# A change to a kernel

A Trainium2 kernel in raw Bass. Each change is traced through the code before it is run; then its result is given, and at the end why.

## The inputs

From the reference program:

~~~python
D_MODEL = 1024
BATCH = 1
SEQ = 1024
DEPTH = 1
GRID_W = 64
CTX_LEN = 256
CHUNK = 128
GMLP_HEADS = 4
GMLP_W = D_MODEL // 2
GMLP_DH = GMLP_W // GMLP_HEADS
MLSTM_HEADS = 4
MLSTM_W = D_MODEL // 2
MLSTM_DH = MLSTM_W // MLSTM_HEADS
D_MIX = GMLP_W + MLSTM_W
CONV_W = 3
N_EXPERTS = 16
EC_FACTOR = 2
D_EXPERT = 2 * D_MODEL
EPS = 1e-6
U_COL = 0
VG_COL = GMLP_W
Q_COL = 2 * GMLP_W
O_COL = Q_COL + MLSTM_W
K_COL = O_COL + MLSTM_W
PROJ_W = K_COL + 2 * MLSTM_W + 4 * MLSTM_HEADS
kernel_name = 'hybrid_gmlp_mlstm_expert_choice_dit_block'
_drawn_inputs = setup_inputs
def setup_inputs(seed: int = 0) -> dict:
    key = jax.random.key(seed)
    ks = jax.random.split(key, 22)
    nrm = lambda k, shape, s: jax.random.normal(k, shape, jnp.float32) * s
    f_bias = jnp.linspace(3.0, 6.0, MLSTM_HEADS, dtype=jnp.float32)
    return {
        'x': nrm(ks[0], (BATCH, SEQ, D_MODEL), 1.0),
        'c': nrm(ks[1], (BATCH, D_MODEL), 1.0),
        'ctx': nrm(ks[2], (BATCH, CTX_LEN, D_MODEL), 1.0),
        'c_ctx': nrm(ks[3], (D_MODEL,), 1.0),
        'w_mod': nrm(ks[4], (DEPTH, D_MODEL, 6 * D_MODEL), 0.5 * D_MODEL ** -0.5),
        'b_mod': nrm(ks[5], (DEPTH, 6 * D_MODEL), 0.02),
        'norm_mix_g': 1.0 + nrm(ks[6], (DEPTH, D_MODEL), 0.02),
        'w_in': nrm(ks[7], (DEPTH, D_MODEL, PROJ_W), D_MODEL ** -0.5),
        'conv_q': nrm(ks[8], (DEPTH, CONV_W, MLSTM_W), CONV_W ** -0.5),
        'conv_k': nrm(ks[9], (DEPTH, CONV_W, MLSTM_W), CONV_W ** -0.5),
        'b_igate': nrm(ks[10], (DEPTH, 2, MLSTM_HEADS), 0.1),
        'b_fgate': f_bias + nrm(ks[11], (DEPTH, 2, MLSTM_HEADS), 0.1),
        'gmlp_ws': nrm(ks[12], (DEPTH, GMLP_HEADS, CHUNK, CHUNK), CHUNK ** -0.5),
        'gmlp_bs': 1.0 + nrm(ks[13], (DEPTH, GMLP_HEADS, CHUNK), 0.02),
        'mlstm_norm_g': 1.0 + nrm(ks[14], (DEPTH, MLSTM_W), 0.02),
        'w_out': nrm(ks[15], (DEPTH, D_MIX, D_MODEL), D_MIX ** -0.5),
        'norm_ffn_g': 1.0 + nrm(ks[16], (DEPTH, D_MODEL), 0.02),
        'w_router': nrm(ks[17], (DEPTH, D_MODEL, N_EXPERTS), D_MODEL ** -0.5),
        'w_gate_e': nrm(ks[18], (DEPTH, N_EXPERTS, D_MODEL, D_EXPERT), D_MODEL ** -0.5),
        'w_up_e': nrm(ks[19], (DEPTH, N_EXPERTS, D_MODEL, D_EXPERT), D_MODEL ** -0.5),
        'w_down_e': nrm(ks[20], (DEPTH, N_EXPERTS, D_EXPERT, D_MODEL), D_EXPERT ** -0.5),
        'final_g': 1.0 + nrm(ks[21], (D_MODEL,), 0.02),
    }
def setup_inputs(seed=0):
    import zlib
    import numpy as np
    out = dict(_drawn_inputs(seed))
    spreads = {}
    factors = {'ctx': 16.374,
     'norm_mix_g': 7.75,
     'b_igate': 64.0,
     'gmlp_bs': 8.0,
     'mlstm_norm_g': 8.0,
     'norm_ffn_g': 8.0,
     'final_g': 7.372}
    for name, (base, spread) in spreads.items():
        noise = np.random.default_rng([zlib.crc32(name.encode()), seed]).standard_normal(out[name].shape)
        drawn = base * np.exp(spread * noise) if base else spread * noise
        out[name] = jnp.asarray(drawn.astype(out[name].dtype))
    for name, factor in factors.items():
        out[name] = (out[name] * factor).astype(out[name].dtype)
    return out
~~~

## The kernel

This version passes the check below. Parts that the changes do not touch are left out, as marked.

~~~python
import math
import concourse.bass as bass
from contextlib import ExitStack
from concourse import mybir
ALU = mybir.AluOpType
ACT = mybir.ActivationFunctionType
AX = mybir.AxisListType
F32 = mybir.dt.float32
F32R = mybir.dt.float32r
BF16 = mybir.dt.bfloat16
U32 = mybir.dt.uint32
P = 128
# ... lines 13 to 15 left out
def hybrid_block(nc, x, c, ctx, c_ctx, w_mod, b_mod, norm_mix_g, w_in, conv_q, conv_k, b_igate, b_fgate,
# ... lines 17 to 21 left out
    KT = D // P
    NT = T // P
    NTC = TC // P
    NE = w_router.shape[2]
    CAP = 2 * T // NE
    H = gmlp_ws.shape[1]
    W = H * P
# ... lines 29 to 42 left out
    MOD_A = 2 * D // W
# ... lines 44 to 77 left out
    with es:
        BASE = 16512
        KB = 1024
        SMALL, G2R, RA, HT, YG, KTR, VTR, QVR, YMR, TAIL, TOP = (
            0, 2816, 6912, 39680, 105216, 121600, 137984, 158624, 175008, 191392, 212856)
        HS, SR, KN, WK = HT, HT + 16 * KB, HT + 32 * KB, HT + 48 * KB
        def at(off, name, shape, dt=F32):
            return nc.alloc_sbuf_tensor_at(name, shape, dt, offset=BASE + off)
# ... lines 86 to 94 left out
        def sem(name):
            return es.enter_context(nc.semaphore(name))
        sm = region(SMALL, G2R)
        ident = sm("ident", [P, P])
        ones = sm("ones", [P, P])
        vcol = sm("vcol", [P, P])
        scol = sm("scol", [P, KT, 2])
        mod = sm("mod", [P, 2 * KT, 2])
        amix = sm("amix", [P, KT, 2])
        stat = sm("stat", [P, 4, 16])
        idx_f = sm("idx_f", [P, NE])
        idx_u = sm("idx_u", [P, NE], U32)
        gatec = sm("gatec", [P, NE])
        epsc = sm("epsc", [P, 1])
# ... lines 109 to 115 stand in the diff
        wsT = at(G2R, "wsT", [P, H, P])
        bsb = at(G2R + 2 * KB, "bsb", [P, H, P])
        bdm = at(G2R, "bdm", [P, H, P], F32R)
# ... lines 119 to 133 left out
        mrow = at(VTR + 8 * KB, "mrow", [P, MOD_A, W])
# ... lines 135 to 165 left out
        tl = region(TAIL, TOP)
# ... lines 167 to 169 left out
        knc = at(TAIL, "knc", [P, NTC, H, P])
        vwc = at(TAIL + 4 * KB, "vwc", [P, NTC, H, V1])
        sel = at(TAIL, "sel", [P, 2 * NT, P], F32R)
# ... lines 173 to 209 left out
        h2T = at(WK + 8 * KB, "h2T", [P, 2, KT, P])
# ... lines 211 to 215 left out
        ot = region(TAIL, TOP)
        wr = ot("wr", [P, KT, NE])
        aff = ot("aff", [P, NT // 2, 2, 32])
        eaff = ot("eaff", [P, NT, NE])
        srt = ot("srt", [P, 2, NT])
        affT = ot("affT", [64, T // 2])
        topv = ot("topv", [64, CAP])
        topi = ot("topi", [64, CAP], U32)
        topf = ot("topf", [64, 2, CAP])
        topc = ot("topc", [P, 2, 2, 32])
# ... lines 226 to 232 stand in the diff
        lgs = ot("lgs", [P, NT, NE])
        gained = at(TAIL + 9280, "gained", [P, D])
        squares = at(TAIL + 13408, "squares", [P, D])
# ... lines 236 to 253 left out
        ps = es.enter_context(nc.psum_tensor("ps", [P, 8, 512], F32))
# ... lines 255 to 268 left out
        selm_ready = sem("selm_ready")
# ... lines 270 to 284 left out
        vec_t = sem("vec_t")
# ... lines 286 to 294 left out
        gst_out = sem("gst_out")
        gl_in = sem("gl_in")
# ... lines 297 to 335 left out
        ym_ready = sem("ym_ready")
# ... lines 337 to 343 left out
        op_done = sem("op_done")
# ... lines 345 to 351 left out
        h2_c = sem("h2_c")
        rt_done = sem("rt_done")
# ... lines 354 to 371 left out
        hid_t = sem("hid_t")
        hidh_done = sem("hidh_done")
        hidl_done = sem("hidl_done")
# ... lines 375 to 381 stand in the diff
        tok_sum = sem("tok_sum")
        tok_sq = sem("tok_sq")
        tok_root = sem("tok_root")
# ... lines 385 to 388 left out
            def link(ins):
                n[0] += 1
                ins.then_inc(s, 1)
                eng.wait_ge(s, n[0])
# ... lines 393 to 413 left out
        NS = len(STEPS)
# ... lines 415 to 418 left out
        ORDER = [chunk(s) for s in range(NT, NS)]
        WO_TURN = [(0, 0), (0, 2), (1, 0), (1, 2), (0, 4), (0, 6), (1, 4), (1, 6)]
        ROOTS = [[slice(2, 6)], [slice(0, 2), slice(6, 8)]]
        assert sorted(ORDER[0:4]) == [2, 3, 4, 5]
        def obank(t):
            return 6 if t == 0 else 2 * (t % 2)
        def hbank(n):
            return 4 + n % 2 if n < 4 else 4
        def rbank(t):
            return 5 if t < NT - 1 else 4
        def fbank(e, r):
            return 6 if isinstance(e, int) and e == 0 and r == 1 else 7
        def col(kind, d, c0):
            a = "UWE".index(kind) * R64 + 32 * d + c0
            return cols[:, a:a + 8 * (H - 1) + 1:8]
        def ctx_col(d, n):
# ... lines 435 to 445 left out
        def _(pool):
            link = chain(pool, pool_step)
            def head_consts():
                link(pool.memset(ident[:], 0.0))
                link(pool.affine_select(out=ident[:], in_=ident[:], compare_op=ALU.not_equal, fill=1.0, base=0,
# ... lines 451 to 453 left out
                pool.tensor_copy(identb[:], ident[:])
# ... lines 455 to 519 left out
            pool.dma_start(wr[:], w_router[0].rearrange("(k p) n -> p k n", p=P)).then_inc(op_in, 16)
# ... lines 521 to 525 left out
            for t in range(NT):
# ... lines 527 to 530 left out
                pool.dma_start(x2[t % X2][:], xf[ORDER[t] * P:(ORDER[t] + 1) * P, :]).then_inc(x_in[XR + t % X2], 16)
# ... lines 532 to 546 left out
            def scatter(e):
                pool.wait_ge(yw_done, e + 1)
                pool.sem_inc(pool_turn, 1)
                pool.indirect_dma_start(
                    out=stream, out_offset=bass.IndirectOffsetOnAxis(ap=idx_e[:, 1:2], axis=0),
                    in_=yw[:, :], in_offset=None, compute_op=ALU.add).then_inc(added, 16)
# ... lines 553 to 576 left out
        def _(sp):
# ... lines 578 to 594 left out
            for n, t in enumerate((gi, gf)):
                for d in range(2):
                    r = n * 2 * H + d * H
                    sp.dma_start(ffn_in[r:r + H, :], t[32 * d:32 * d + H, TC:TA]).then_inc(gst_out, 16)
            sp.wait_ge(gst_out, 64)
            for n, t in enumerate((rI, rF)):
                src = ffn_in[n * 2 * H:(n + 1) * 2 * H, :].rearrange("r (c t) -> (r c) t", t=P)
                sp.dma_start(t[:], src).then_inc(gl_in, 16)
# ... lines 603 to 620 left out
            for m in range(EC):
                if m < ESLOT:
                    sp.wait_ge(op_done, NT + 1)
# ... lines 624 to 632 left out
            for t in range(NT):
                sp.dma_start(finv[:, t, :], stream[t * P:(t + 1) * P, :]).then_inc(fin_in[t], 16)
# ... lines 635 to 639 left out
        def _(act):
# ... lines 641 to 662 left out
            def norm_copy(t):
# ... lines 664 to 666 left out
                act.activation(dst, ps[:, tbank(t), :].rearrange("p (k t) -> p k t", k=hk), ACT.Copy).then_inc(xt_free_a, 1)
            def gates_high():
                act.wait_ge(gates_in, 8 * 16)
                act.activation(wgh[:], wgr[:], ACT.Copy).then_inc(hp_hi, 1)
            def piece_high(i):
                act.wait_ge(hp_in[i % 2], 16 * (i // 2 + 1))
                act.activation(hph[i % 2][:], hpr[i % 2][:], ACT.Copy).then_inc(hp_hi, 1)
# ... lines 674 to 680 left out
            for k in range(KT):
                act.wait_ge(h_mod, k + 1 if k < KT // 2 else k + 1 + KT // 2)
                act.activation(hTh[:, k], hTr[:, k], ACT.Copy).then_inc(h_hi, 1)
            act.wait_ge(h_mod, 2 * KT)
            act.activation(hch[:], hcr[:], ACT.Copy).then_inc(h_hi, 1)
            act.wait_ge(ws_t, 1)
            act.activation(wsT[:], ps[:, 6, :].rearrange("p (h q) -> p h q", h=H), ACT.Copy).then_inc(wsT_ready, 1)
# ... lines 688 to 745 left out
            for n in range(NTC + NT):
# ... lines 747 to 749 left out
                if n == 4:
# ... lines 751 to 756 left out
                    act.activation(xF[0:R64, :], rX[:], ACT.Copy).then_inc(row_act, 1)
                if n == 7:
                    act.wait_ge(row_dve, 5)
                    act.activation(xM[R64:P, :], tM[:], ACT.Copy)
                    act.activation(xF[R64:P, :], tX[:], ACT.Copy).then_inc(row_act, 1)
            for n in range(NTC):
                act.wait_ge(ckt_t, NTC)
                act.activation(knc[:, n], ps[:, 4 + n, :].rearrange("p (h d) -> p h d", h=H), ACT.Copy).then_inc(ckt_c, 1)
# ... lines 765 to 807 left out
            def out_high(i):
# ... lines 809 to 811 left out
                act.activation(woh[n][:, k:k + 2], wor[n][:, k:k + 2], ACT.Copy).then_inc(wo_hi, 1)
# ... lines 813 to 817 left out
            def head_scale(n):
                act.wait_ge(hscale_ready, n // 4 + 1)
                for h in range(H):
                    last = act.activation(hs[:, ORDER[n], h], hs[:, ORDER[n], h], ACT.Identity,
                                          scale=rsd[:, ORDER[n], h:h + 1], bias=mv[:, ORDER[n], h, 0:1])
                last.then_inc(hn_ready, 1)
            def gated_high(n):
                act.wait_ge(ym_ready, n + 1)
                act.activation(ymTh[ORDER[n]][:], ymT[:, :, ORDER[n] * P:(ORDER[n] + 1) * P], ACT.Copy).then_inc(ym_hi, 1)
            act.wait_ge(cols_ready, 1)
            for s in range(NS + 1):
                if s < NS:
# ... lines 830 to 838 left out
                    if s < NT:
                        act.wait_ge(qk_done, s + 1)
                        act.activation(sS[:, c0], ps[:, 1, :].rearrange("p (h t) -> p h t", h=H),
                                       ACT.Copy).then_inc(sk_c, 1)
                        act.wait_ge(kt_t, s + 1)
                        act.activation(kn[:, c0], ps[:, 0, :].rearrange("p (h d) -> p h d", h=H),
                                       ACT.Copy).then_inc(sk_c, 1)
# ... lines 846 to 853 left out
                if s > NT:
# ... lines 855 to 857 left out
                    for h in range(H):
                        last = act.activation(htmp[:, s % 2, h], num_view(h // 2, s - 1)[:, h % 2, 0:P], ACT.Copy,
                                              scale=den[:, (s - 1) % 2, 2, h:h + 1])
                    last.then_inc(h_scaled, 1)
                if 1 <= s <= H:
                    act.activation(ygTh[:, s - 1], ygT[:, s - 1], ACT.Copy).then_inc(yg_hi, 1)
# ... lines 864 to 876 left out
            gated_high(0)
            gated_high(1)
            head_scale(3)
            gated_high(2)
            head_roots(1)
            head_scale(4)
            gated_high(3)
            head_scale(5)
# ... lines 885 to 891 stand in the diff
            def stream_square(t):
                act.wait_ge(x2_ready, t + 1)
                act.dma_start(stream[ORDER[t] * P:(ORDER[t] + 1) * P, :], x2[t % X2][:]).then_inc(x2_out[t % X2], 16)
                if t >= 1:
                    act.wait_ge(ss2_ready, t)
                link(act.activation(squares[:], x2[t % X2][:], ACT.Square, accum_out=stat[:, 0, t:t + 1]))
                act.activation(stat[:, 1, t:t + 1], stat[:, 0, t:t + 1], ACT.Sqrt, bias=epsc[:],
                               scale=1.0 / D).then_inc(ss2_ready, 1)
            def features_out(t):
                act.wait_ge(h2_ready, t + 1)
                act.dma_start(ffn_in[ORDER[t] * P:(ORDER[t] + 1) * P, :], h2[:, t % 2, :]).then_inc(h2_out[t % 2], 16)
            for t in range(NT):
# ... lines 904 to 906 left out
                if t < 2:
                    head_scale(t + 6)
                    gated_high(t + 4)
                elif t == 2:
                    feature_copy(0)
                    feature_copy(1)
                elif t == 3:
                    feature_copy(2)
                if 3 <= t < 5:
                    gated_high(t + 3)
# ... lines 917 to 922 stand in the diff
            features_out(NT - 1)
            def features_high(e, r):
                act.wait_ge(xe_t, 2 * e + r + 1)
                hk = KT // 2
                act.activation(xeh[:, r * hk:(r + 1) * hk], ps[:, fbank(e, r), :].rearrange("p (k t) -> p k t", k=hk),
                               ACT.Copy).then_inc(xeh_done, 1)
            def split_high(e, m, first):
                if m % 2 == 0:
                    pm = m // 2
                    act.wait_ge(e_in[pm % ESLOT], e * (16 * EC // ESLOT) + 16 * (pm // ESLOT + 1))
                if not first or m >= 4:
# ... lines 934 to 940 stand in the diff
                act.activation(stat[:, 1, t:t + 1], stat[:, 0, t:t + 1], ACT.Sqrt, bias=epsc[:],
                               scale=1.0 / D).then_inc(froot_ready, 1)
            def expert(e, first, last):
                for m in range(2 * EC):
# ... lines 945 to 954 left out
                    if m % 4 == 1 and 9 <= m < 4 * GUC + 6:
                        q = (m - 9) // 4
                        act.wait_ge(hid_t, e * GUC + q + 1)
                        act.activation(hidh[:, 4 * q:4 * q + 4], ps[:, 4, :].rearrange("p (k t) -> p k t", k=4),
                                       ACT.Copy).then_inc(hidh_done, 1)
# ... lines 960 to 980 left out
        def _(pe):
            def mm(o, l, r, start, stop):
                return pe.matmul(o, l, r, start=start, stop=stop)
            def mm3(o, lh, ll, rh, rl, start, stop):
                mm(o, ll, rh, start, False)
                mm(o, lh, rl, False, False)
                return mm(o, lh, rh, False, stop)
            pe.wait_ge(consts_in, 1)
            pe.wait_ge(vecs_in, 16 * 7)
            pe.transpose(ps[:, 4, 0:NVEC], vecs[0:NVEC, :], ident[0:NVEC, 0:NVEC]).then_inc(vec_t, 1)
            def token_tile(t):
# ... lines 992 to 995 left out
                for k in range(KT):
                    last = pe.transpose(ps[:, tbank(t) + k // 4, k % 4 * P:(k % 4 + 1) * P],
                                        xs[t % XS][:, k * P:(k + 1) * P], ident[:])
                last.then_inc(xt_ready, 1)
            def mod_rows(n):
# ... lines 1001 to 1004 left out
                for k in range(KT):
                    r = 32 * (k % 4)
                    last = mm(ps[r:r + 2, 6 + n % 2, :], scol[:, k, :], moda[n][:, k, :], k < 4, k >= 4)
                last.then_inc(moda_done, 1)
            def mod_cols(n):
                pe.wait_ge(moda_c, n + 1)
# ... lines 1011 to 1017 stand in the diff
                    mm(ps[:, bank, 0:moving.shape[-1]], stationary, moving, True, True)
            for b in range(6, 8):
                for c in range(4):
                    mm(ps[:, b, c * P:(c + 1) * P], ident[:], ident[:], True, True)
# ... lines 1022 to 1046 left out
            for k in range(KT):
# ... lines 1048 to 1057 left out
                if k == 5:
                    pe.wait_ge(ws_in, 16)
                    pe.wait_ge(moda_ready, 4)
                    for h in range(H):
                        last = pe.transpose(ps[:, 6, h * P:(h + 1) * P], wsraw[:, h], ident[:])
# ... lines 1063 to 1071 left out
            def mod_reduce(i):
# ... lines 1073 to 1075 left out
                mm(ps[0:MOD_B, 7, :], onesel[:, i, :], macc[:, i % 2, :], i == 0, i == MOD_B - 1).then_inc(modb_done, 1)
            def chain_ends():
                pe.wait_ge(row_dve, 2)
                pe.wait_ge(wsT_ready, 1)
                pe.transpose(ps[0:1, 6, 0:R64], mxc[:, 0:1], ident[0:R64, 0:R64])
                pe.transpose(ps[0:1, 6, R64:2 * R64], mxc[:, 1:2], ident[0:R64, 0:R64])
                pe.transpose(ps[0:1, 6, 2 * R64:2 * R64 + ROWS], mcc[:, 0:1], ident[0:ROWS, 0:ROWS])
                pe.transpose(ps[0:1, 6, 2 * R64 + ROWS:2 * R64 + 2 * ROWS], mcc[:, 1:2],
                             ident[0:ROWS, 0:ROWS]).then_inc(row_pe, 1)
            def chain_back():
# ... lines 1086 to 1088 left out
                mm(ps[0:R64, 6, 400:401], mprow_n, ones[0:1, 0:1], True, True).then_inc(row_pe, 1)
# ... lines 1090 to 1147 left out
            for n in range(NT):
                if n >= 2:
                    pe.wait_ge(s_free, n - 1)
                for h in range(H):
                    last = mm(ps[:, 6 + n % 2, h * P:(h + 1) * P], vg[:, n, h * P:(h + 1) * P], wsT[:, h], True, True)
# ... lines 1153 to 1155 left out
            def front(s):
# ... lines 1157 to 1160 left out
                mm(ps[:, 2, :], identb[:], maskb[:, d].rearrange("p h t -> p (h t)"), True, False)
                mm(ps[:, 2, :], sel[:, NT * d + c0], bdm[:].rearrange("p h t -> p (h t)"), False, True).then_inc(m_done, 1)
                if s >= 1:
                    pe.wait_ge(qs_done, s)
                mm(ps[:, 3, :], sel[:, NT * d + c0], bdf[:].rearrange("p h t -> p (h t)"), True, True).then_inc(f_done, 1)
                if s < NT:
                    if s >= 1:
                        pe.wait_ge(sk_c, 2 * s - 1)
                    for h in range(H):
                        last = mm(ps[:, 1, h * P:(h + 1) * P], kT[:, h, a:b], qT[:, h, a:b], True, True)
# ... lines 1171 to 1173 left out
                    for h in range(H):
                        last = pe.transpose(ps[:, 0, h * P:(h + 1) * P], kT[:, h, a:b], ident[:])
                    last.then_inc(kt_t, 1)
            def back(s):
# ... lines 1178 to 1190 left out
                for h in range(H):
                    o = num_view(h // 2, s)[:, h % 2, :]
                    mm(o, et[:, s % 2, h], vt[:, NTC + c0, h], True, False)
                    last = mm(o, qs[:, s % 2, h], state[:, d, h], False, True)
# ... lines 1195 to 1201 left out
                for h in range(H):
                    last = mm(ps[:, 6 + h // 2, h % 2 * V1:(h % 2 + 1) * V1], kn[:, c0, h], vw[:, s % 2, h], True, True)
# ... lines 1204 to 1213 left out
                    front(s + 1)
                back(s)
            def head_turn(n):
                pe.wait_ge(hn_ready, n + 1)
                if n >= 2:
                    pe.wait_ge(ym_ready, n - 1 if n < 5 else n)
                for h in range(H):
                    last = pe.transpose(ps[:, hbank(n), h * P:(h + 1) * P], hs[:, ORDER[n], h], ident[:])
                last.then_inc(hn_t, 1)
            def out_product(t, n, k):
                a, b = ORDER[t] * P, (ORDER[t] + 1) * P
                if k < H:
                    yh, yl = ygTh[:, k, a:b], ygTl[:, k, a:b]
                else:
                    yh, yl = ymTh[ORDER[t]][:, k - H], ymTl[:, k - H, a:b]
# ... lines 1229 to 1236 left out
            def out_rest(t):
# ... lines 1238 to 1243 left out
                last.then_inc(op_done, 1)
            def out_part(t, n, ks):
                for k in ks:
                    last = out_product(t, n, k)
                return last
            def router_columns():
                pe.wait_ge(op_in, 16 * 8)
                pe.wait_ge(ym_ready, 4)
                pe.transpose(ps[:, 5, 256:256 + 3 * KT], vec3[:], ident[0:3 * KT, 0:3 * KT]).then_inc(vec_t, 1)
            def router_bias():
                pe.wait_ge(vcol_ready, 2)
                mm(ps[:, 5, 384:384 + NE], ones[:], brow[:], True, True).then_inc(vec_t, 1)
# ... lines 1256 to 1263 left out
            head_turn(0)
            head_turn(1)
            out_first(1, range(2, H))
            head_turn(2)
            head_turn(3)
# ... lines 1269 to 1271 left out
            head_turn(4)
            out_rest(2)
            head_turn(5)
            def to_features(t):
                pe.wait_ge(x2_ready, t + 1)
                if t >= 1:
                    pe.wait_ge(h2_c, t)
                else:
                    pe.wait_ge(op_free, 1)
                for k in range(KT):
                    last = pe.transpose(ps[:, 6 + k // 4, k % 4 * P:(k % 4 + 1) * P],
                                        x2[t % X2][:, k * P:(k + 1) * P], ident[:])
                last.then_inc(h2_t, 1)
            def route(t):
                if t == 0:
                    pe.wait_ge(vcol_ready, 3)
                if t < NT - 1:
# ... lines 1289 to 1300 stand in the diff
                half = out_part(t, 0, range(KT))
                if t == NT - 1:
                    half.then_inc(op_done, 1)
                if t == 3:
                    router_bias()
# ... lines 1306 to 1329 stand in the diff
            last.then_inc(aff_t, 1)
            pe.wait_ge(top_ready, 1)
            for i in range(2):
                last = pe.transpose(ps[:, 2, 64 * i:64 * (i + 1)], topf[:, i], ident[0:64, 0:64])
            last.then_inc(top_t, 1)
            def features(e, r):
# ... lines 1336 to 1341 left out
                for k in range(hk):
                    last = pe.transpose(ps[:, fbank(e, r), k * P:(k + 1) * P], xe[:, (r * hk + k) * P:(r * hk + k + 1) * P],
                                        ident[:])
                last.then_inc(xe_t, 1)
            def expert(e, first, last_one):
                for m in range(2 * EC):
# ... lines 1348 to 1351 left out
                    if pm < 2 * GUC:
# ... lines 1353 to 1357 left out
                        for kk in range(hk):
                            k = hf * hk + kk
                            w = whv[m % 4][:, kk * W:(kk + 1) * W]
                            mm(o, xeh[:, k], w, k == 0, False)
                            mm(o, xel[:, k], w, False, False)
                        pe.wait_ge(lo_done, e * (2 * EC) + m + 1)
                        for kk in range(hk):
                            k = hf * hk + kk
                            last = mm(o, xeh[:, k], wlv[m % 4][:, kk * W:(kk + 1) * W], False, k == KT - 1)
                    else:
# ... lines 1368 to 1372 left out
                        for kk in range(hk):
                            for n in range(2):
                                w = whv[m % 4][:, kk * D + n * W:kk * D + (n + 1) * W]
                                mm(ps[:, 5 + n, :], hidh[:, k0 + kk], w, k0 + kk == 0, False)
                                mm(ps[:, 5 + n, :], hidl[:, k0 + kk], w, False, False)
                        pe.wait_ge(lo_done, e * (2 * EC) + m + 1)
                        for kk in range(hk):
                            for n in range(2):
                                last = mm(ps[:, 5 + n, :], hidh[:, k0 + kk],
# ... lines 1382 to 1384 left out
                    if m % 4 == 1 and 5 <= m < 4 * GUC + 2:
# ... lines 1386 to 1389 left out
                        for k in range(4):
                            last = pe.transpose(ps[:, 4, k * P:(k + 1) * P], hid[:, q % 2, k * P:(k + 1) * P], ident[:])
# ... lines 1392 to 1404 left out
        def _(dve):
            link = chain(dve, dve_step)
            dve.wait_ge(vec_t, 1)
            dve.tensor_copy(vcol[:, 0:NVEC], ps[:, 4, 0:NVEC]).then_inc(vcol_ready, 1)
            def token_norm(t):
                dve.wait_ge(ss_ready, t + 1)
                link(dve.reciprocal(stat[:, 2, t:t + 1], stat[:, 1, t:t + 1]))
                dve.tensor_scalar(xs[t % XS][:], xs[t % XS][:], stat[:, 2, t:t + 1], None,
# ... lines 1413 to 1421 left out
            def mod_copy(n):
                dve.wait_ge(moda_done, n + 1)
                dve.tensor_copy(mrow[:, n, :], ps[:, 6 + n % 2, :]).then_inc(moda_c, 1)
            def mod_bias(n):
                nc4 = W // P
                a = MOD_ORDER[n] * nc4
                bias = vcol[:, VROW["b_mod"] + a:VROW["b_mod"] + a + nc4].unsqueeze(2).to_broadcast([P, nc4, 2])
                dve.wait_ge(moda_t, n + 1)
                link(dve.tensor_tensor(mod[:, a:a + nc4, :],
                                       ps[:, 6 + n % 2, 0:2 * nc4].rearrange("p (j c) -> p j c", c=2),
                                       bias, ALU.add))
                if a >= KT:
                    k = a - KT
                    mixg = vcol[:, VROW["mix_g"] + k:VROW["mix_g"] + k + nc4].unsqueeze(2).to_broadcast([P, nc4, 2])
                    link(dve.scalar_tensor_tensor(out=amix[:, k:k + nc4], in0=mod[:, a:a + nc4, :], scalar=1.0,
                                                  in1=mixg, op0=ALU.add, op1=ALU.mult))
# ... lines 1438 to 1440 left out
                dve.tensor_tensor(hpl[i % 2][:], hpr[i % 2][:], hph[i % 2][:].bitcast(F32),
                                  ALU.subtract).then_inc(hp_lo, 1)
            dve.wait_ge(consts_in, 1)
# ... lines 1444 to 1450 stand in the diff
                    gates_low()
                else:
                    {"t": token_norm, "e": token_copy, "r": mod_copy, "c": mod_bias}[what[0]](int(what[1:]))
            dve.wait_ge(xt_free_a, NTC + NT)
            dve.wait_ge(xt_free_v, NTC + NT)
            def h_shift(k):
                dve.tensor_scalar(hTr[:, k], hTr[:, k], amix[:, k, 0:1], mod[:, k, 0:1],
                                  ALU.mult, ALU.add).then_inc(h_mod, 1)
# ... lines 1459 to 1461 left out
            def hc_shift(k):
                dve.tensor_scalar(hcr[:, k], hcr[:, k], amix[:, k, 1:2], mod[:, k, 1:2],
                                  ALU.mult, ALU.add).then_inc(h_mod, 1)
# ... lines 1465 to 1490 left out
            def mod_partial(i):
                if i >= 2:
                    dve.wait_ge(modb_done, i - 1)
                for j in range(MBQ):
                    q = MBQ * i + j
                    dve.wait_ge(x_in[q % 3], 16 * (XS_TURNS[q % 3] + q // 3 + 1))
                    for r in range(2):
# ... lines 1498 to 1500 left out
                        else:
                            last = dve.scalar_tensor_tensor(out=macc[:, i % 2], in0=mbw[:, q % 3, r],
                                                            scalar=scol[:, k, 0:1], in1=macc[:, i % 2],
                                                            op0=ALU.mult, op1=ALU.add)
# ... lines 1505 to 1509 left out
            def conv(dst, src, n, g0, ct):
# ... lines 1511 to 1513 left out
                link(dve.scalar_tensor_tensor(out=dst, in0=src[:, 1:n + 1], scalar=tap(1), in1=dst,
                                              op0=ALU.mult, op1=ALU.add))
                return dve.scalar_tensor_tensor(out=dst, in0=src[:, 2:n + 2], scalar=tap(2), in1=dst,
                                                op0=ALU.mult, op1=ALU.add)
# ... lines 1518 to 1529 left out
            dve.wait_ge(gl_in, 32)
# ... lines 1531 to 1659 left out
            dve.tensor_tensor(macc[0:MOD_B, 0, :], ps[0:MOD_B, 7, :], macc[0:MOD_B, 0, :], ALU.add).then_inc(modb_ready, 1)
# ... lines 1661 to 1706 left out
            def add_head(s):
                c1 = chunk(s)
                dve.wait_ge(h_scaled, s - NT + 1)
                dve.tensor_tensor(hs[:, c1], hs[:, c1], htmp[:, (s + 1) % 2], ALU.add).then_inc(h_done, 1)
# ... lines 1711 to 1728 left out
            def head_gate(n):
                yv = ymT[:, :, ORDER[n] * P:(ORDER[n] + 1) * P]
                dve.wait_ge(hn_t, n + 1)
                dve.tensor_tensor(yv, yv, ps[:, hbank(n), :].rearrange("p (h t) -> p h t", h=H),
                                  ALU.mult).then_inc(ym_ready, 1)
            def gated_low(n):
                a, b = ORDER[n] * P, (ORDER[n] + 1) * P
                dve.wait_ge(ym_hi, n + 1)
                dve.tensor_tensor(ymTl[:, :, a:b], ymT[:, :, a:b], ymTh[ORDER[n]][:].bitcast(F32),
                                  ALU.subtract).then_inc(ym_lo, 1)
# ... lines 1739 to 1776 left out
            head_gate(0)
            head_gate(1)
            gated_low(0)
            gated_low(1)
            out_low(6)
            out_low(7)
            head_gate(2)
            for n in range(4, NT):
                head_stats(n)
            gated_low(2)
            head_gate(3)
            head_factors(1)
            def normed(t):
                dve.wait_ge(ss2_ready, t + 1)
                link(dve.reciprocal(stat[:, 2, ORDER[t]:ORDER[t] + 1], stat[:, 1, t:t + 1]))
                if t >= 2:
                    dve.wait_ge(h2_out[t % 2], 16 * (t // 2))
                link(dve.scalar_tensor_tensor(out=h2[:, t % 2], in0=x2[t % X2][:], scalar=stat[:, 2, ORDER[t]:ORDER[t] + 1],
# ... lines 1795 to 1797 left out
            def shifted(t):
                dve.tensor_tensor(h2[:, t % 2], h2[:, t % 2], b2row[:], ALU.add).then_inc(h2_ready, 1)
            dve.wait_ge(op_in, 16 * 8)
            link(dve.scalar_tensor_tensor(out=a2row[:], in0=a2row[:], scalar=1.0, in1=ffng[:], op0=ALU.add,
                                          op1=ALU.mult))
            gated_low(3)
            def router_weights():
# ... lines 1805 to 1815 stand in the diff
                link(dve.tensor_copy(crow[:], ps[:, 5, 384:384 + NE]))
                link(dve.tensor_tensor(lgs[:], ps[:, 5, 0:NT * NE].rearrange("p (n e) -> p n e", n=NT),
                                       stat[:, 2, 0:NT].unsqueeze(2).to_broadcast([P, NT, NE]), ALU.mult))
                link(dve.tensor_tensor(lgs[:], lgs[:], crow[:].unsqueeze(1).to_broadcast([P, NT, NE]), ALU.add))
            def stream_tile(t):
                c = [slice(0, D)] if t < NT - 1 else [slice(n * W, (n + 1) * W) for n in range(2)]
                for i, s in enumerate(c):
                    dve.wait_ge(op_done, t + 1 + i)
                    if t >= 1:
                        dve.wait_ge(x2_ready, t)
                    src = two(obank(t), obank(t) + 2)[:, s]
                    dve.tensor_tensor(gained[:, s], src, grow[:, s], ALU.mult).then_inc(op_free, 1)
                    dve.wait_ge(op_free, t + 1 + i)
# ... lines 1829 to 1834 stand in the diff
            head_gate(4)
            stream_tile(1)
            gated_low(4)
            normed(0)
            head_gate(5)
            stream_tile(2)
            normed(1)
            gated_low(5)
# ... lines 1843 to 1853 stand in the diff
                normed(t)
            dve.wait_ge(rt_done, NT)
            c7 = ORDER[NT - 1]
            link(dve.scalar_tensor_tensor(out=lgs[:, c7], in0=ps[:, 4, c7 * NE:(c7 + 1) * NE], scalar=stat[:, 2, c7:c7 + 1],
                                          in1=crow[:], op0=ALU.mult, op1=ALU.add))
            link(dve.tensor_reduce(srt[:, 0, :], lgs[:], AX.X, ALU.max))
            dve.tensor_tensor(eaff[:], lgs[:], srt[:, 0, :].unsqueeze(2).to_broadcast([P, NT, NE]),
                              ALU.subtract).then_inc(ex_arg, 1)
            dve.wait_ge(ex_done, 1)
            link(dve.tensor_reduce(srt[:, 1, :], eaff[:], AX.X, ALU.add))
            link(dve.reciprocal(srt[:, 1, :], srt[:, 1, :]))
            for q in range(2):
                n = slice(q * NT // 2, (q + 1) * NT // 2)
                last = dve.tensor_tensor(aff[:, :, q, 0:NE], eaff[:, n],
                                         srt[:, 1, n].unsqueeze(2).to_broadcast([P, NT // 2, NE]), ALU.mult)
# ... lines 1869 to 1883 left out
            link(dve.tensor_scalar(topf[32:64, 0], topf[32:64, 0], float(T // 2), None, ALU.add))
# ... lines 1885 to 1892 left out
            link(dve.tensor_tensor(idx_u[:], idx_f[:], ib, ALU.add))
# ... lines 1894 to 1972 left out
            for n in range(2):
                dve.tensor_tensor(tok[:, n * W:(n + 1) * W], tok[:, n * W:(n + 1) * W],
                                  yw[:, n * W:(n + 1) * W], ALU.add).then_inc(tok_sum, 1)
            dve.wait_ge(tok_sq, 2)
            dve.tensor_tensor(lastst[:, 1, 0:1], lastst[:, 0, 0:1], lastst[:, 0, 1:2], ALU.add).then_inc(tok_sq, 1)
# ... lines 1978 to 2004 left out
~~~

## The check

Each version is built for the chip and then run in the instruction-level simulator with its race detector on. The run must end, and the outputs must be finite and agree with the reference within bounds. A version can fail by a data race, a semaphore race, a deadlock, NaN or inf, wrong values, a read of memory that it has not written, or a refusal by the build. The simulator fills memory that was never written with NaN and refuses most reads of bytes that still belong to an earlier tile.

## Change 1, to the kernel above

~~~diff
--- before.py
+++ after.py
@@ -109,7 +109,7 @@
         floorc = sm("floorc", [P, 1])
         identb = sm("identb", [P, P], BF16)
         gbias = sm("gbias", [P, 1])
-        selm = sm("selm", [P, 2])
+        sel16 = sm("sel16", [P, NE])
         g2row = at(G2R, "g2row", [P, D])
         vecs = at(G2R, "vecs", [P, P])
         wsraw = at(G2R + 512, "wsraw", [P, H, P])
@@ -226,7 +226,8 @@
         topm = ot("topm", [P, NE])
         vec3 = ot("vec3", [3 * KT, P])
         cc = ot("cc", [P, 3, KT])
-        wra = ot("wra", [P, KT, NE])
+        wra = at(TAIL + 19104, "wra", [P, KT, 32])
+        part = at(TAIL + 20128, "part", [P, 2, P])
         wrb = ot("wrb", [P, KT, NE])
         brow = ot("brow", [P, NE])
         crow = ot("crow", [P, NE])
@@ -375,7 +376,10 @@
         yw_done = sem("yw_done")
         added = sem("added")
         gate_ready = sem("gate_ready")
-        fin_in = [sem(f"fin_in{i}") for i in range(NT)]
+        fin_in = [sem(f"fin_in{i}") for i in range(NT - 2)] + [gst_out, gl_in]
+        FIN_BASE = [0] * (NT - 2) + [64, 32]
+        rt_part = sem("rt_part")
+        rt_held = sem("rt_held")
         froot_ready = sem("froot_ready")
         fin_ready = sem("fin_ready")
         out_in = sem("out_in")
@@ -885,7 +889,7 @@
             def feature_copy(t):
                 act.wait_ge(h2_t, t + 1)
                 if t >= 2:
-                    act.wait_ge(rt_done, t - 1)
+                    act.wait_ge(rt_part, t - 1)
                 k0 = 0 if t < NT - 1 else H
                 act.activation(h2T[:, t % 2, k0:], two(6 if k0 == 0 else 7, 8).rearrange("p (k t) -> p k t", k=KT - k0),
                                ACT.Copy).then_inc(h2_c, 1)
@@ -917,6 +921,8 @@
                 if t >= 1:
                     features_out(t - 1)
             feature_copy(NT - 1)
+            act.wait_ge(rt_part, NT)
+            act.activation(part[:, (NT - 1) % 2], ps[:, 5, P:2 * P], ACT.Copy).then_inc(rt_held, 1)
             act.activation(stat[:, 3, 0:1], epsc[:], ACT.Exp)
             act.wait_ge(ex_arg, 1)
             act.activation(eaff[:], eaff[:], ACT.Exp).then_inc(ex_done, 1)
@@ -934,7 +940,7 @@
                     act.wait_ge(mm_done, e * (2 * EC) + m - 3)
                 act.activation(whv[m % 4], eview(m), ACT.Copy).then_inc(hi_done, 1)
             def final_root(t):
-                act.wait_ge(fin_in[t], 16)
+                act.wait_ge(fin_in[t], FIN_BASE[t] + 16)
                 if t >= 1:
                     act.wait_ge(froot_ready, t)
                 link(act.activation(xe[:], finv[:, t, :], ACT.Square, accum_out=stat[:, 0, t:t + 1]))
@@ -1011,7 +1017,7 @@
                 if n == 0:
                     pe.wait_ge(selm_ready, 1)
                 for ct in range(W // P):
-                    last = mm(ps[:, 6 + n % 2, 2 * ct:2 * ct + 2], mrow[:, n, ct * P:(ct + 1) * P], selm[:], True, True)
+                    last = mm(ps[:, 6 + n % 2, 2 * ct:2 * ct + 2], mrow[:, n, ct * P:(ct + 1) * P], sel16[:, 0:2], True, True)
                 last.then_inc(moda_t, 1)
             def keep_clock(bank, stationary, moving, n):
                 for _ in range(n):
@@ -1289,12 +1295,17 @@
                     pe.wait_ge(h2_c, t + 1)
                 else:
                     pe.wait_ge(xt_free_v, NTC + NT + 1)
+                if t >= 1:
+                    pe.wait_ge(rt_held, t)
                 for k in range(KT):
                     if t == NT - 1 and k == H:
                         pe.wait_ge(h2_c, t + 1)
-                    last = mm(ps[:, rbank(t), ORDER[t] * NE:(ORDER[t] + 1) * NE], h2T[:, t % 2, k], wra[:, k, :],
-                              k == 0, k == KT - 1)
-                last.then_inc(rt_done, 1)
+                    r = 32 * (k % 4)
+                    last = mm(ps[r:r + 32, 5, P:2 * P], wra[:, k, :], h2T[:, t % 2, k], k < 4, k >= 4)
+                last.then_inc(rt_part, 1)
+            def route_sum(t):
+                pe.wait_ge(rt_held, t + 1)
+                mm(ps[:, rbank(t), ORDER[t] * NE:(ORDER[t] + 1) * NE], part[:, t % 2], sel16[:], True, True).then_inc(rt_done, 1)
             for t in range(3, NT):
                 pe.wait_ge(ym_lo, t + 1)
                 pe.wait_ge(op_free, t - 1)
@@ -1306,24 +1317,37 @@
                     to_features(0)
                 if t == 4:
                     route(2)
+                    route_sum(1)
+                elif t > 4:
+                    route_sum(t - 2)
                 out_part(t, 1, range(H))
                 if t == 3:
                     route(0)
                     to_features(1)
                 else:
                     to_features(t - 1)
-                out_part(t, 1, range(H, KT)).then_inc(op_done, 1)
+                    if t == 4:
+                        route_sum(2)
+                if t == NT - 1:
+                    out_part(t, 1, range(H, KT - 1))
+                    route(t - 1)
+                    out_part(t, 1, range(KT - 1, KT)).then_inc(op_done, 1)
+                else:
+                    out_part(t, 1, range(H, KT)).then_inc(op_done, 1)
                 if t == 3:
+                    route_sum(0)
                     route(1)
                     to_features(2)
                     head_turn(6)
-                else:
+                elif t < NT - 1:
                     if t == 4:
                         head_turn(7)
                     route(t - 1)
+            route_sum(NT - 2)
             to_features(NT - 1)
             keep_clock(0, ident[:], ident[:], 7)
             route(NT - 1)
+            route_sum(NT - 1)
             pe.wait_ge(aff_ready, 1)
             for n in range(NT // 2):
                 last = pe.transpose(ps[0:64, 0, n * P:(n + 1) * P], aff[:, n].rearrange("p a e -> p (a e)"), ident[:])
@@ -1444,7 +1468,7 @@
             link(dve.tensor_reduce(hmr[:], ident[:].rearrange("p (a c) -> p a c", c=NT), AX.X, ALU.add))
             dve.tensor_reduce(hm[:], hmr[:].rearrange("p (z h) -> p h z", z=4), AX.X, ALU.add)
             link(dve.tensor_reduce(sred[:], ident[:].rearrange("p (z h c) -> p z c h", z=4, h=H), AX.X, ALU.add))
-            dve.tensor_reduce(selm[:], ident[:].rearrange("p (j c) -> p c j", j=4)[:, 0:2], AX.X, ALU.add).then_inc(selm_ready, 1)
+            dve.tensor_reduce(sel16[:], ident[:].rearrange("p (j c) -> p c j", j=4)[:, 0:NE], AX.X, ALU.add).then_inc(selm_ready, 1)
             dve.tensor_reduce(selc[:], sred[:].rearrange("p (z d) c -> p d c z", z=2), AX.X, ALU.add)
             for what in HEAD_DVE:
                 if what == "g":
@@ -1805,11 +1829,17 @@
                 dve.wait_ge(vec_t, 2)
                 link(dve.tensor_copy(cc[:].rearrange("p i k -> p (i k)"), ps[:, 5, 256:256 + 3 * KT]))
                 dve.tensor_tensor(wrb[:], wr[:], cc[:, 2].unsqueeze(2).to_broadcast([P, KT, NE]), ALU.mult)
+                link(dve.memset(wra[:], 0.0))
                 link(dve.scalar_tensor_tensor(out=cc[:, 0], in0=cc[:, 0], scalar=1.0, in1=cc[:, 1], op0=ALU.add,
                                               op1=ALU.mult))
                 dve.tensor_reduce(brow[:], wrb[:].rearrange("p k e -> p e k"), AX.X, ALU.add).then_inc(vcol_ready, 1)
-                dve.tensor_tensor(wra[:], wr[:], cc[:, 0].unsqueeze(2).to_broadcast([P, KT, NE]),
+                dve.tensor_tensor(wra[:, :, 0:NE], wr[:], cc[:, 0].unsqueeze(2).to_broadcast([P, KT, NE]),
                                   ALU.mult).then_inc(vcol_ready, 1)
+            def route_held(t):
+                dve.wait_ge(rt_part, t + 1)
+                if t >= 2:
+                    dve.wait_ge(rt_done, t - 1)
+                dve.tensor_copy(part[:, t % 2], ps[:, 5, P:2 * P]).then_inc(rt_held, 1)
             def router_logits():
                 dve.wait_ge(vec_t, 3)
                 dve.wait_ge(rt_done, NT - 1)
@@ -1829,6 +1859,8 @@
                     if i == 0:
                         dve.wait_ge(x_in[XR + t % X2], 16 * (XS_TURNS[XR + t % X2] + t // X2 + 1))
                     last = dve.tensor_tensor(x2[t % X2][:, s], x2[t % X2][:, s], gained[:, s], ALU.add)
+                    if t == NT - 1 and i == 0:
+                        route_held(t - 1)
                 last.then_inc(x2_ready, 1)
             stream_tile(0)
             router_weights()
@@ -1843,11 +1875,17 @@
             normed(2)
             link(dve.memset(aff[:], 0.0))
             for t in range(3, NT):
+                if t == 3:
+                    route_held(0)
+                if t == 4:
+                    route_held(2)
                 stream_tile(t)
                 if t == NT - 1:
                     router_logits()
                     dve.wait_ge(h2_t, NT)
                     dve.tensor_copy(h2T[:, t % 2, 0:H], ps[:, 6, :].rearrange("p (k t) -> p k t", k=H)).then_inc(xt_free_v, 1)
+                if t < NT - 1:
+                    route_held(t - 1 if t >= 4 else 1)
                 if t + 3 < NT:
                     head_gate(t + 3)
                     gated_low(t + 3)
~~~

### Trace

1. Hunks, in order.
- `selm` [P,2] becomes `sel16` [P,16].
- `wra` leaves `ot` for TAIL+19104, shape [P,8,32]; new `part` [P,2,P] at TAIL+20128.
- `fin_in[6]`, `fin_in[7]` reuse `gst_out`, `gl_in` with bases 64, 32; new `rt_part`, `rt_held`.
- ACT `feature_copy` waits on `rt_part`; ACT copies `ps[:,5,128:256]` to `part[:,1]` for t=7; `final_root` uses `FIN_BASE`.
- PE `mod_cols` reads `sel16[:,0:2]`; `route` writes `ps[r:r+32,5,128:256]`; new `route_sum`; calls reordered.
- DVE builds `sel16`, memsets `wra`, gains `route_held`.

2. Space. SMALL grows by 64-8 = 56 B; the lines after `sel16` are `at`, so it is the last `sm` entry. Raw sum: 3×512 + 64+128+64+256 + 3×64 + 4+4+256+4+64 = 2572 of 2816; the allocator's padding is left out. TAIL: `squares` ends at 13408+4096 = 17504; `wra` is 1024 B, 19104 to 20128; `part` 1024 B, to 21152; TOP-TAIL = 21464, leaving 312 B. The `ot` region shrinks. Other tensors placed above 17504 are in lines left out.

3. `sel16`. `ident` viewed `p (j c) -> p c j`, j=4, c=32, summed over j gives 1 where p%32 == c. Columns 0:2 equal the old `selm`. `route_sum` reads it after PE's earlier `selm_ready` wait.

4. Arithmetic of `route`. Quadrant k%4 takes k (start) and k+4 (accumulate). Output partition r+e, column token. The Trainium skill, PSUM page, says a starting matmul clears written-bits only for its bank and the quadrants it writes, so the four groups are independent. `route_sum` gives out[token,e] = Σ_p part[p,token]·sel16[p,e], all four quadrants. Rows 16..31 are multiplied by 0; they are finite because `wra` is zeroed, linked before the write of `wra[:,:,0:NE]`; `route(0)` waits `vcol_ready` 3. All 128 partitions of `part` are written. Column tiles of 32 at 0/32/64/96 match the form of `mod_rows`, and the tensor page allows those positions.

5. Can `route_sum` (start=True, bank 5, all quadrants) clear bits inside an open group? No `route_sum` call lies inside `route`'s k loop, and matmuls run in program order. Columns: sums 0:128, partials 128:256, `cc` source 256:280, bias 384:400; disjoint.

6. PE order: r0; s0, r1; r2, s1; s2; r3; s3; r4; s4; r5; s5; r6; s6; r7; s7. DVE order: held0 (t=3), held1, held2 (t=4), held3, held4, held5, held6 (inside `stream_tile(7)`); ACT gives the eighth. `rt_held` counts come in order; ACT's increment follows `rt_part` 8, which needs `rt_held` 7 through r7.

7. Deadlock? r1 needs held0, placed before `stream_tile(3)`, needing r0 only. r2 needs held1, after `stream_tile(3)` (op_done 4, issued before r1). t=4 `route_sum(2)` needs held2, after `head_gate(6)` and `normed(3)`; `head_turn(6)` comes earlier on PE. At t=7, r6 needs held5, after `stream_tile(6)` (op_done 7). held6 follows op_done 8 (the half) and `rt_part` 7; r6 precedes the last `out_part`. `router_logits` needs `rt_done` 7: s6 needs held6, already issued. Parts of the ACT loop (904-906) are left out; the printed waits form no cycle.

8. `part` slots. held(t) waits `rt_done` t-1, so s(t-2) has read the slot. ACT's write of `part[:,1]` must follow s5: `feature_copy(7)` waits `h2_t` 8, incremented by `to_features(7)`, issued after s5 and s6. Partials region: r(t) waits `rt_held` t, so the copy has finished. `h2T` reuse: `rt_part` t-1 marks r(t-2), now the reader.

9. Bank 5 across engines. The PSUM page warns that two engines on one bank and quadrant collide even at disjoint columns. Each DVE read held(t) must be ordered against every PE write to bank 5.
- held0: after r0; next PE bank-5 write s0 waits `rt_held` 1. `router_bias` precedes r0.
- held1: after r1, which follows s0; next write r2 waits `rt_held` 2.
- held2: waits `rt_part` 3 (r2) and `rt_done` 1. PE issues `route(2)` then `route_sum(1)`. s1 waits only `rt_held` 2. Is held2 ordered after s1? Its waits are `rt_part` 3 and `rt_done` t-1 = 1 (s0). Earlier DVE instructions: `head_gate(6)` waits `hn_t` 7 (`head_turn(6)`, end of PE's t=3), `gated_low(6)`, `normed(3)` waits ACT's `ss2_ready` 4 and `h2_out`. On ACT, `feature_copy(2)` waits `h2_t` 3 and `rt_part` 1, both before r2; `h2_t` 4 comes from `to_features(3)`, after s1, but this route needs ACT to wait on it. `to_features(3)` needs `x2_ready` 4 only, and the printed ACT loop calls only `feature_copy(2)` at t=3; lines 904-906 are left out. No printed wait puts held2 after s1, and s1 does not wait for held2. So s1's write of `ps[:,5,...]` and held2's read of `ps[:,5,128:256]` are unordered in the same bank, all quadrants.

10. Remaining pairs. held3: after r3, which follows s2; s3 waits `rt_held` 4. held4, held5 likewise. held6: after r6; s5 was issued before r6; s6 waits `rt_held` 7. `router_logits` reads bank 5 after `rt_done` 7; r7 now writes bank 5 rather than 4, but waits `xt_free_v`, incremented by the DVE copy issued after the linked reads of `router_logits`. ACT's read follows r7 and `h2_c`; s7 writes bank 4 after `rt_held` 8. `head_turn` n≥4 uses bank 4; `head_gate(7)` reads it long before s7, ordered through `ym_lo`.

11. Does the t=4 overlap occur in time? s1 is one 16-column matmul right behind r2; held2 becomes eligible when r2 completes, if DVE has finished `normed(3)`. r2 waits `rt_held` 2, from held1, after which DVE still runs `head_gate(6)`, `gated_low(6)` and `normed(3)`, the last waiting on ACT's square and root. In time s1 likely ends first, and the bytes differ (columns below 128 against 128:256). By ordering, nothing links the two.

12. Reused semaphores. `gst_out` reaches 64 from four DMAs, waited by SP at 64; `gl_in` reaches 32 from two, waited by DVE. The final loads bring them to 80 and 48, matching `FIN_BASE[t]+16`. SP issues them much later, after its own waits on the expert phase. Any other waits on `fin_in` would be in lines left out; with a plain 16 they would pass early, but the diff shows only `final_root` waiting.

13. Weighing. Shapes, counts and byte-level dependencies close. The one printed gap is `route_sum(1)` writing bank 5 with `route_held(2)` reading it, unordered on every schedule, though at disjoint columns and probably apart in time. The check lists a PSUM bank conflict as a data race, and no wait on `rt_done` 2 guards held2. Forecast: a data race on bank 5 at t=4; a pass remains plausible should only overlap in time or in bytes be flagged.

Verdict before the run: it fails with a data race (chance of passing: 46 in 100).

### Result

The version failed with a data race.

~~~text
PsumBankConflict: PSUM bank conflict (core 0): DVE READ(ps) and the earlier PE WRITE(ps) both use PSUM bank 5, partitions 0-31, and nothing orders them: the earlier instruction is PE instruction #2608 and engine DVE is only synchronized with PE instructions through #2607.
Prior Instruction I-4744 :  PE Matmult wait:S[rt_held]>=2 out=[dt.float32@ps_set+2608:[[4096, 128], [1, 16]]] in=[dt.float32@sel16_63_set:[[16, 128], [1, 16]], dt.float32@part_199_set+128:[[256, 128], [1, 128]]] start_tensor_calc=True stop_tensor_calc=True tile_size=(128, 128) tile_position=(0, 0)  update:S[rt_done]++1
Current Instruction I-7382 : DVE TensorCopy wait:S[rt_done]>=1 out=[dt.float32@part_199_set:[[256, 128], [1, 128]]] in=[dt.float32@ps_set+2688:[[4096, 128], [1, 128]]]  update:S[rt_held]++1
  F
~~~

## Trying a fix

Step 9 found it: PE #2608 is `route_sum(1)` (`rt_held` 2), and the DVE copy waiting `rt_done` 1 is `route_held(2)`, synchronized only through #2607, the end of `route(2)`. Raising the wait to `rt_done` t requires `route_sum(1)` to finish first.

~~~diff
--- before.py
+++ after.py
@@ -1839,5 +1839,5 @@
                 dve.wait_ge(rt_part, t + 1)
                 if t >= 2:
-                    dve.wait_ge(rt_done, t - 1)
+                    dve.wait_ge(rt_done, t)
                 dve.tensor_copy(part[:, t % 2], ps[:, 5, P:2 * P]).then_inc(rt_held, 1)
             def router_logits():
~~~

Count 2 arrives from `route_sum(1)`, which needs only `rt_held` 2, already supplied by `route_held(1)`, so no cycle forms. For t from 3 to 6, sum t-1 already precedes `route(t)` on PE, so the higher count adds no dependency. The next write, `route_sum(2)`, waits for `rt_held` 3. The remaining risk is a later fault hidden by the first, such as an overlap with left-out tensors or a left-out `fin_in` wait; a pass is favoured. Chance of passing: 84 in 100.

The patched version passed the check.

The run confirms that waiting for `rt_done` t closes the gap; the patched version was not run on a chip. It cures the fault: only `route_held(2)` gains order, since later sums t-1 already precede `route(t)` on PE. What it gives up is the freedom of that copy to run beside `route_sum(1)`. Issuing `route_sum(1)` before `route(2)` should also serve, untested.

## Why change 1 failed

The Trainium skill's PSUM page gives the rule: two engines on one bank and quadrant must be ordered, whatever the columns. Before the change `route` wrote the logits of every tile but the last straight into bank 5, and DVE read those only after `rt_done` NT-1. On a chip, an actual overlap would raise a collision error and can corrupt the read (not run).

The trace in hindsight. Step 9 decided it: it named the pair, the bank and the missing order, and the message confirms them. Two side statements are false, and neither changes the conclusion. Step 9 says `to_features(3)` needs `x2_ready` 4 only, but its code also has `pe.wait_ge(h2_c, t)` for t >= 1, so it needs `h2_c` 3 too. Step 13 says the check lists a PSUM bank conflict as a data race, but the text of the check names a data race and does not mention PSUM banks.

The result settles the doubt of steps 11 and 13: the check flags a missing order on one bank even at disjoint columns. It also shows that the left-out ACT lines raised in step 9 give no order. Steps 2, 7 and 12 rested partly on left-out lines, and step 11's timing was a guess; the patched version passes with the `wra` and `part` offsets and `FIN_BASE` unchanged.

To carry over. When a change adds an access to a PSUM bank, list every engine's accesses to that bank and check that any two from different engines on one quadrant are ordered by waits, directly or through other instructions, even at disjoint columns. A read's wait for its own producer does not order it against a PE write issued after that producer.
